# A change to a kernel

A Trainium2 kernel in raw Bass. Each change is traced through the code before it is run; then its result is given, and at the end why.

## The inputs

From the reference program:

~~~python
D_MODEL = 1024
BATCH = 1
SEQ = 1024
DEPTH = 1
N_META = 16
EPS = 1e-6
POOL_WINDOWS = (2, 4, 8, 16)
N_POOL_GROUPS = 4
D_POOL = D_MODEL // 2
POOL_GROUP = D_POOL // N_POOL_GROUPS
N_HEADS = 8
D_LAT = D_MODEL // 8
N_IDX_HEADS = 8
D_IDX = 32
INDEX_SCALE = (N_IDX_HEADS ** -0.5) * (D_IDX ** -0.5)
ATTN_SCALE = D_LAT ** -0.5
Q_BLOCK = 128
TOP_K_MAX = 256
D_CONV = D_MODEL // 2
CONV_WIDTH = 3
N_BRANCH = 3
D_FF = -(-8 * D_MODEL // (3 * 256)) * 256
SPLITS = (D_POOL, N_HEADS * D_LAT, D_LAT, N_IDX_HEADS * D_IDX, D_IDX,
          N_IDX_HEADS, D_CONV, D_CONV, D_CONV, N_BRANCH * D_MODEL)
N_IN = sum(SPLITS)
MEM_LEN = 256
HEAD_DIM = 64
CHUNK = 128
A_GROUPS = 4
A_WIDTH = D_MODEL // 2
A_GROUP_W = A_WIDTH // A_GROUPS
SWA_HEADS = 4
SWA_KV_HEADS = 2
SWA_WIDTH = SWA_HEADS * HEAD_DIM
SWA_KV_WIDTH = SWA_KV_HEADS * HEAD_DIM
WINDOW = 128
MEM_HEADS = 4
MEM_WIDTH = MEM_HEADS * HEAD_DIM
MIX_WIDTH = A_WIDTH + SWA_WIDTH + MEM_WIDTH
N_BUCKETS = 32
NEG = -1e30
def setup_inputs(seed=0):
    out = dict(first_inputs(seed))
    for name, value in second_inputs(seed + 1).items():
        if name != "x":
            out[name + "_2"] = value
    return out
def setup_inputs(seed=0):
    import zlib
    import numpy as np
    out = dict(_drawn_inputs(seed))
    spreads = {}
    factors = {'b_gate': 8.0,
     'kv_norm_g': 3.459,
     'mem_norm_g_2': 8.0,
     'v_norm_g_2': 17.576,
     'v_norm_b_2': 41.808,
     'attn_sinks_2': 129.772,
     'b_spatial_2': 5.51,
     'rel_bias_2': 28.044}
    for name, (base, spread) in spreads.items():
        noise = np.random.default_rng([zlib.crc32(name.encode()), seed]).standard_normal(out[name].shape)
        drawn = base * np.exp(spread * noise) if base else spread * noise
        out[name] = __import__('jax').numpy.asarray(drawn.astype(out[name].dtype))
    for name, factor in factors.items():
        out[name] = (out[name] * factor).astype(out[name].dtype)
    return out
~~~

## The kernel

This version passes the check below. Parts that the changes do not touch are left out, as marked.

~~~python
from contextlib import ExitStack
import numpy as np
import concourse.bass as bass
from concourse import mybir
ALU = mybir.AluOpType
ACT = mybir.ActivationFunctionType
F32 = mybir.dt.float32
F32R = mybir.dt.float32r
P = 128
D = 1024
KD = D // P
S = 1024
META = 16
T = S + META
EPS = 1e-6
# ... lines 16 to 21 left out
BANK = 512
NB = S // P
# ... lines 24 to 26 left out
SWA_SPAN = 3 * P
# ... lines 28 to 43 left out
def linear_plan():
    panels, tiles = [], []
    def panel(key, n_tiles):
        panels.append(key)
        tiles.extend((key, j) for j in range(n_tiles))
# ... lines 49 to 71 left out
    for m in range(KD):
        panel(("g1", m), 2)
    for h in range(2):
        for m in range(KD):
            panel(("wb%d" % h, m), 1)
    for h in range(2):
        for m in range(KD):
            panel(("wo%d" % h, m), 1)
    return panels, tiles
def second_plan():
    panels, ticks = [], []
    def panel(key, n):
        panels.append(key)
        ticks.extend((key, j) for j in range(n))
    for m in range(2):
        panel(("mk", m), 1)
    for m in range(2):
        panel(("mv", m), 1)
    panels += [("au", 0), ("au", 1)]
    ticks += [(("au", m), j) for j in range(2) for m in range(2)]
    for m in range(4):
        panel(("av", m), 2)
    for m in range(2, 4):
        panel(("au", m), 2)
    panel(("sk", 0), 2)
    panel(("sv", 0), 2)
    for m in range(2):
        panel(("sq", m), 2)
    for m in range(2):
# ... lines 101 to 108 stand in the diff
    upper += [("sp", n) for n in range(8)] + [("svt", 0), ("svt", 1)]
    return panels, ticks, upper
def bucket_table():
    table = np.zeros((64, SWA_SPAN), np.float32)
# ... lines 113 to 120 left out
def build(nc, I, out, scratch):
# ... lines 122 to 127 left out
    PANELS2, TICKS2, UPPER = second_plan()
    PB2, L2 = PB, L0
    AT2 = {key: PB2 + n for n, key in enumerate(PANELS2)}
    TICK2 = {key: L2 + n for n, key in enumerate(TICKS2)}
    THROUGH2 = {key: max(n for (k_, _), n in TICK2.items() if k_ == key) + 1 for key in PANELS2 if (key, 0) in TICK2}
# ... lines 133 to 139 stand in the diff
            return THROUGH[p]
        return THROUGH2[PANELS2[p - PB2]]
    q_scratch, g1_scratch, x2_scratch, rb_scratch = scratch["q"], scratch["g1"], scratch["x2"], scratch["rb"]
    h_scratch, as_scratch, wt_scratch, xt_scratch = scratch["h"], scratch["as"], scratch["wt"], scratch["xt"]
    w_in2 = I["w_in_2"][0]
# ... lines 145 to 151 stand in the diff
            w, c = w_in2, {"av": AV2, "au": AU2, "sk": SK2, "sv": SV2, "sq": SQ2, "mq": MQ2, "z": Z2}[kind] + P * m
        return w[:, c:c + P].rearrange("(k p) c -> p k c", p=P)
    w_in = I["w_in"][0]
    def panel_source(key):
        kind, m = key
        cols = {"c": C0, "kw": KI0, "qi": QI0 + P * m, "u": U0 + P * m, "q": Q0 + P * m, "cb": CB0 + P * m,
                "cc": CC0 + P * m, "cu": CU0 + P * m, "g0": G0 + P * m, "g1": G0 + D + P * m, "g2": G0 + 2 * D + P * m}
        if kind in cols:
            w, c = w_in, cols[kind]
        elif kind == "poolw":
            return I["pool_w"][0].rearrange("g c d -> c g d")
        else:
            w, c = I[{"wa": "w_a", "wb0": "w_b", "wb1": "w_b", "wc": "w_c", "wo0": "w_o", "wo1": "w_o"}[kind]][0], P * m
        return w[:, c:c + P].rearrange("(k p) c -> p k c", p=P)
    with ExitStack() as ctx:
        at = [1152]
        def place(name, shape, dt, offset=None):
            if offset is None:
                offset = at[0]
                at[0] += -(-int(np.prod(shape[1:])) * 4 // 32) * 32
            return nc.alloc_sbuf_tensor_at(name, shape, dt, offset=offset)
        def sem(name):
            return ctx.enter_context(nc.semaphore(name))
        x_hi = place("x_hi", [P, KD, T], F32R)
        x_lo = place("x_lo", [P, KD, T], F32R)
        W_RAW = at[0]
        w_raw = place("w_raw", [P, 2, KD * P], F32)
        w_hi = place("w_hi", [P, 2, KD * P], F32R)
        w_lo = place("w_lo", [P, 2, KD * P], F32R)
# ... lines 181 to 186 left out
        RA = at[0]
        at[0] += 4 * 2 * T * 4
        RB = at[0]
# ... lines 190 to 216 left out
        osum = place("osum", [P, 3, NB], F32)
        turn = place("turn", [P, 4], F32)
        ST = at[0]
# ... lines 220 to 308 left out
        n_sq2 = [place("n_sqa", [P, 2, BANK], F32, RA + 24 * S), place("n_sqb", [P, 2, BANK], F32, ST + 8 * S)]
        RS = 1152 + 2 * KD * T * 4 + 6 * KD * P * 4
        x2_s = place("x2_s", [P, 4, S], F32, RA + 16 * S)
        memt_hi = place("memt_hi", [P, KD, MEM], F32R, RS)
        memt_lo = place("memt_lo", [P, KD, MEM], F32R, RS + 8 * S)
        vln_lo = place("vln_lo", [P, NB, BANK], F32R, RA + 16 * S)
        vd_hi = place("vd_hi", [P, NB, 2, P], F32R, RA)
        vd_lo = place("vd_lo", [P, NB, 2, P], F32R, RA + 8 * S)
        kd_hi = place("kd_hi", [P, 2, S], F32R, RA + 16 * S)
        kd_lo = place("kd_lo", [P, 2, S], F32R, RA + 24 * S)
        wy = place("wy", [P, NB, BANK], F32, RA)
        mem_junk = place("mem_junk", [P, 2, D], F32, W_RAW + 16 * S)
        av_s = place("av_s", [P, 4, S], F32, RB)
        vln_hi = place("vln_hi", [P, NB, BANK], F32R, RB + 16 * S)
# ... lines 323 to 326 left out
        x2_tok = place("x2_tok", [P, NB, D], F32, RB)
        yz = place("yz", [P, KD, S], F32, RS)
        mem_tok = place("mem_tok", [P, 2, D], F32, RS + 16 * S)
        kd_f = place("kd_f", [P, 2, S], F32, RS + 16 * S)
        vgb = place("vgb", [P, BANK], F32, RS + 24 * S)
        vbb = place("vbb", [P, BANK], F32, RS + 26 * S)
        bsp = place("bsp", [P, 4, P], F32, RS + 28 * S)
# ... lines 334 to 340 stand in the diff
        mv_lo = place("mv_lo", [P, 2, MEM], F32R, ST + 6 * S)
        bias = place("bias", [P, 4, 2 * P], F32, ST + 8 * S)
        wt_hi = place("wt_hi", [P, 4, P], F32R, ST + 12 * S)
        wt_lo = place("wt_lo", [P, 4, P], F32R, ST + 14 * S)
        vn_s = place("vn_s", [P, 2, BANK], F32, ST + 16 * S)
        mv_f = place("mv_f", [P, 2, MEM], F32, RS + 16 * S)
# ... lines 347 to 351 left out
        z_s = place("z_s", [P, BANK], F32, RS + 32 * S)
        assert ST + 28 * S <= 229344
        fg_row = place("fg_row", [P, D], F32, ST + 24 * S)
        pg = place("pg", [P, D], F32, ST + 12 * S)
        sq_junk = place("sq_junk", [P, 2, BANK], F32, ST + 16 * S)
        ps = ctx.enter_context(nc.psum_tensor("ps", [P, 8, BANK], F32))
# ... lines 358 to 360 left out
        raw_load = [sem("raw_load0"), sem("raw_load1")]
        whi_done, wlo_done, lin_full, pair_full = sem("whi_done"), sem("wlo_done"), sem("lin_full"), sem("pair_full")
# ... lines 363 to 376 left out
        q_load, qhi_done, qlo_done = sem("q_load"), sem("qhi_done"), sem("qlo_done")
# ... lines 378 to 381 left out
        mhi_done, mlo_done, xres_load, h_done = sem("mhi_done"), sem("mlo_done"), sem("xres_load"), sem("h_done")
# ... lines 383 to 392 left out
        zt_done, b_done = sem("zt_done"), sem("b_done")
        mx_step, pn_step, pt_full = sem("mx_step"), sem("pn_step"), sem("pt_full")
        pvg_done = sem("pvg_done")
        os_step, osrt_done = sem("os_step"), sem("osrt_done")
        oa_done, ob_done, pg_load, rb_const = sem("oa_done"), sem("ob_done"), sem("pg_load"), sem("rb_const")
        zg_done, nlo_odd, vn_ready, mx_step2, on_done, sink_done = sem("zg_done"), sem("nlo_odd"), sem("vn_ready"), sem("mx_step2"), sem("on_done"), sem("sink_done")
        x2_store, x2_load, o_store = [sem(f"x2_store{n}") for n in range(4)], sem("x2_load"), [sem(f"o_store{n}") for n in range(4)]
# ... lines 400 to 402 left out
        SCORES = [(b, k0 + ch * w, w, hg) for b in range(NB) for k0, nch, w in pieces(b) for ch in range(nch) for hg in range(2)]
# ... lines 404 to 414 left out
        LOGITS_TO = [sum(4 * len(pieces(b)) for b, _ in GROUPS[:n + 1]) for n in range(len(GROUPS))]
# ... lines 416 to 431 left out
        x2g_done, X2G_0 = wsp_done, 1
# ... lines 433 to 461 left out
        wy_done, WY_0 = cv_in, 32
        wysq_done, WYSQ_0 = sq_done, 9
        ysq_done, YSQ_0 = cv_tap, 12
# ... lines 465 to 486 left out
        yloa_done, YLOA_0 = mlo_done, 2 * KD
        vlnlo_done, VLNLO_0 = pooled_done, 4
        kdlo_done, KDLO_0 = brlo_done, 12
        ylob_done, YLOB_0 = qlo_done, NB
        pv_full, PV_0 = pv_step, CHUNKS_TO[-1]
        up_full, UP_0 = xt_full, 24
        lg_full, LG_0 = pair_full, len(SCORES) + LOGITS_TO[-1]
# ... lines 494 to 513 left out
        UNITS2 = [(b, kind) for b in range(NB) for kind in range(2)]
# ... lines 515 to 584 left out
        def x_source(y):
            prod, k = FIRST[y // 4], y % 4
            return {"P1": mix[:, k, half(0)], "P2": mix[:, 4 + k, half(0)], "P4": mix[:, 4 + k, half(1)], "P7": wdr[:, k, :],
                    "P5": mix[:, 4 + k, half(1)], "P6": mix[:, k, half(1)], "P3": mix[:, 4 + k, half(0)]}[prod]
        def added(z):
            return z if z < 8 else z - 1
        def half(h):
            return slice(BANK * h, BANK * h + BANK)
        SPLIT_STEPS = (3 * HJ + 5, 3 * HJ + 8, 5 * HJ + 5, 5 * HJ + 8, 6 * HJ + 6, 6 * HJ + 9)
        NORMED_AT = 5 * HJ + 9
        PRE_AT = {3: 0, 6: 4, 4: 8, 5: 12}
        def normed_tile(q):
            return (n_st if q < KD else n_st2)[q % 4][:, :]
# ... lines 598 to 603 stand in the diff
            meta, x = I["meta"], I["x"][0]
            sp.dma_start(x_tok[0:META, 0, :], meta).then_inc(x_load[0], 16)
            sp.dma_start(x_tok[META:P, 0, :], x[0:P - META, :]).then_inc(x_load[0], 16)
            for r in range(1, 9):
                sp.dma_start(x_tok[0:tile_rows(r), r, :], x[P * r - META:P * r - META + tile_rows(r), :]).then_inc(x_load[r], 16)
            def load(p, src):
                if p >= 2:
                    sp.wait_ge(wlo_done, p - 1)
                dst = w_raw[:, p % 2, 0:width(p)]
                sp.dma_start(dst.rearrange("p (k c) -> p k c", c=P) if len(src.shape) == 3 else dst, src).then_inc(raw_load[p % 2], 16)
            w_gu, w_dn = I["w_gate_up"][0], I["w_down"][0]
# ... lines 615 to 625 left out
            def load_gate(n):
# ... lines 627 to 629 left out
                sp.dma_start(g1h[:, n % 2, :], g1_scratch[m][:, half(h)]).then_inc(g1_load[n % 2], 16)
# ... lines 631 to 636 left out
            for p, key in enumerate(PANELS):
# ... lines 638 to 690 left out
                if key == ("wo1", 3):
                    for i in range(KD):
                        sp.wait_ge(h_done, i + 1)
                        sp.dma_start(h_scratch[i][:, half(0)], mix[:, i, half(0)]).then_inc(hs_store, 16)
            load_residual(14)
            load_residual(15)
            for m in range(KD):
                sp.wait_ge(h_done, KD + m + 1)
                sp.dma_start(h_scratch[m][:, half(1)], mix[:, m, half(1)]).then_inc(hs1_store, 16)
# ... lines 700 to 730 left out
            for s in range(STEPS):
# ... lines 732 to 760 left out
                if s == 24:
                    sp.wait_ge(rb_const, 4)
                    sp.wait_ge(blk_done, BLK_DONE_0 + M2)
                    sp.dma_start(relb[0:32, 0:4], I["rel_bias_2"]).then_inc(c2_load, 16)
                    sp.dma_start(onehot[:, :], I["bucket_table"]).then_inc(c2_load, 16)
                    sp.dma_start(w_sp[:, :, :], I["w_spatial_2"][0].rearrange("g t s -> t g s")).then_inc(c2_load, 16)
                    sp.dma_start(vgb[:, :], I["v_norm_g_2"][0].partition_broadcast(P)).then_inc(c2_load, 16)
                    sp.dma_start(vbb[:, :], I["v_norm_b_2"][0].partition_broadcast(P)).then_inc(c2_load, 16)
                    sp.dma_start(bsp[:, :, :], I["b_spatial_2"][0].partition_broadcast(P)).then_inc(c2_load, 16)
                    sp.dma_start(sink_n[:, :], I["attn_sinks_2"][0].partition_broadcast(P)).then_inc(c2_load, 16)
                    sp.dma_start(mem_tok[:, :, :], I["mem_2"][0].rearrange("(r p) d -> p r d", p=P)).then_inc(mem_load, 16)
            for key in PANELS2[6:]:
                load(AT2[key], second_source(key))
# ... lines 774 to 777 left out
                if key == ("wout", 2):
                    for n in range(4):
                        sp.wait_ge(x2_store[n], 32)
                    sp.wait_ge(lg_full, LG_0 + len(UNITS2))
                    sp.dma_start(x2_tok[:, :, :], x2_scratch.rearrange("(r p) d -> p r d", p=P)).then_inc(x2_load, 16)
                    sp.wait_ge(pt_full, len(TURN_AT))
                    sp.dma_start(pg[:, :], I["post_norm_g_2"][0].partition_broadcast(P)).then_inc(pg_load, 16)
                    sp.wait_ge(pv_full, PV_0 + len(UNITS2))
                    sp.dma_start(fg_row[:, :], I["final_g"].partition_broadcast(P)).then_inc(x2_load, 16)
# ... lines 787 to 793 stand in the diff
        def _(pe):
            def open_tile(n):
                if n >= 4:
                    pe.wait_ge(*released(*TILES[n - 4]))
# ... lines 798 to 800 left out
            def product(key, rhs_hi, rhs_lo, chunks, kd=KD, extra=None, ready=None, behind=None):
                p = PANEL_AT[key]
                s = p % 2
                pe.wait_ge(wlo_done, p + 1)
                for j, (t0, n) in enumerate(chunks):
                    b = open_tile(TILE_AT[key, j])
                    for k in range(kd):
                        if ready is not None:
                            pe.wait_ge(mlo_done, ready + k + 1)
                        for i, (w, r) in enumerate(((w_hi, rhs_hi), (w_hi, rhs_lo), (w_lo, rhs_hi))):
# ... lines 811 to 816 left out
                    mm.then_inc(lin_full, 1)
# ... lines 818 to 852 left out
            def first_tile(kind, j, group, between=None):
                p = PANEL_AT[kind, 0]
                pe.wait_ge(wlo_done, p + 1)
                pe.wait_ge(xlo_done, KD * group + KD)
                b, (t0, n) = open_tile(TILE_AT[(kind, 0), j]), FULL[j]
                for k in range(KD):
# ... lines 859 to 861 left out
                    if k == KD - 1:
                        mm.then_inc(lin_full, 1)
# ... lines 864 to 875 left out
            for j, (t0, w) in enumerate(FULL):
                b = open_tile(TILE_AT[("csum", 0), j])
                pe.wait_ge(csq_done, j + 1)
                pe.matmul(ps[:, b, 0:w], ones[:, :], c_sq[:, t0:t0 + w], start=True, stop=True).then_inc(lin_full, 1)
# ... lines 880 to 883 left out
            mm.then_inc(lin_full, 1)
# ... lines 885 to 901 left out
            for m in range(4):
                scored_product("u", m, FULL)
                if m == 2:
                    pe.wait_ge(cn_done, 1)
                    for j, (t0, tiles, _) in enumerate(XGROUPS):
# ... lines 907 to 909 left out
                        mm.then_inc(lin_full, 1)
# ... lines 911 to 913 left out
            pe.wait_ge(wlo_done, p + 1)
            for g in range(4):
                pe.wait_ge(pooled_done, g + 1)
                for j, (t0, w) in enumerate(HALF):
# ... lines 918 to 920 left out
                    mm.then_inc(lin_full, 1)
# ... lines 922 to 949 left out
            def dense(i, parts=(0, 1)):
                key, j = BEHIND[i]
                p, n = PANEL_AT[key], TILE_AT[key, j]
                if 0 in parts:
                    pe.wait_ge(wlo_done, p + 1)
# ... lines 955 to 971 left out
                if 1 in parts:
                    mm.then_inc(lin_full, 1)
# ... lines 974 to 1117 left out
            def linear(key, j, rhs_hi, rhs_lo, t0, n, inside=None):
                p = AT2[key]
                at = LIN_AT[key, j]
                pe.wait_ge(wlo_done, p + 1)
# ... lines 1122 to 1131 left out
                mm.then_inc(lin_full, 1)
# ... lines 1133 to 1162 left out
            def both_panels(j, t0):
                at = [LIN_AT[("au", m), j] for m in range(2)]
                for m in range(2):
                    pe.wait_ge(wlo_done, AT2["au", m] + 1)
                    pe.wait_ge(*released2(*LINEAR2[at[m] - 3]))
                for k in range(KD):
                    pe.wait_ge(nlo_odd if k % 2 else nlo_even, 4 * j + k // 2 + 1)
                    for m in range(2):
# ... lines 1171 to 1173 left out
                        if k == KD - 1:
                            mm.then_inc(lin_full, 1)
# ... lines 1176 to 1258 left out
            def logits2(n):
# ... lines 1260 to 1269 left out
                mm.then_inc(lg_full, 1)
# ... lines 1271 to 1278 left out
            def values2(n):
                blk, kind = UNITS2[n]
# ... lines 1281 to 1295 left out
            for n in range(len(UNITS2)):
                if n + 1 < len(UNITS2):
                    logits2(n + 1)
                turn2(n)
# ... lines 1300 to 1324 stand in the diff
        def _(act):
            def split(p):
                if p >= PB2 + len(PANELS2):
                    return
                act.wait_ge(raw_load[p % 2], 16 * (p // 2 + 1))
                if p >= 2:
                    act.wait_ge(lin_full, through(p - 2))
                act.copy(w_hi[:, p % 2, 0:width(p)], w_raw[:, p % 2, 0:width(p)]).then_inc(whi_done, 1)
            def split_behind(key):
                split(PANEL_AT[key] + 2)
            def tile(key, j):
                act.wait_ge(lin_full, TILE_AT[key, j] + 1)
                return tile_bank(key, j)
            for name, row in VEC.items():
                n = int(np.prod(I[name].shape)) // P
                a = I[name]
# ... lines 1341 to 1351 left out
            for gi, (t0, tiles, w) in enumerate(XGROUPS):
# ... lines 1353 to 1360 left out
                act.activation(rstd[0:k, tiles[0]:tiles[-1] + 1], rstd[0:k, tiles[0]:tiles[-1] + 1], ACT.Sqrt).then_inc(rt_done, 1)
# ... lines 1362 to 1400 left out
            for m in range(4):
# ... lines 1402 to 1409 left out
                if m == 1:
                    act.wait_ge(cinv_done, 1)
                    act.activation(c_rs[:, :], c_rs[:, :], ACT.Sqrt).then_inc(crt_done, 1)
# ... lines 1413 to 1498 left out
            def evict(i):
                key, j = BEHIND[i]
                m = key[1]
                if key[0] == "g1":
# ... lines 1503 to 1505 left out
                    act.activation(g1_ring[:, m % 2, half(j)], ps[:, b, :], ACT.Sigmoid, bias=v("b_gate", KD + m)).then_inc(g1_done, 1)
# ... lines 1507 to 1555 left out
            for j, (t0, w) in enumerate(HALF):
                if j:
                    act.wait_ge(lin_full, TILE_AT[("wb1", KD - 1), 0] + 1)
# ... lines 1559 to 1563 left out
            def squares(h, m):
# ... lines 1565 to 1568 left out
                act.activation(n_sq[:, m % 2, :], mix[:, m, half(h)], ACT.Square).then_inc(sqa_done, 1)
# ... lines 1570 to 1594 left out
            def root(h):
                act.wait_ge(nst_step, 2 * h + 2)
                act.activation(nst[:, 4, 4 * h:4 * h + 4], nst[:, 1, 4 * h:4 * h + 4], ACT.Sqrt).then_inc(nrt_done, 1)
# ... lines 1598 to 1651 left out
            def final_squares(z):
                m, h = FINAL[z]
                act.wait_ge(dn_done, 9 + z if z < 8 else 24 if z < 12 else 13 + z)
                for st in range(2):
# ... lines 1656 to 1658 left out
                    act.activation(dst, mix[:, m, half(h)], ACT.Square, scale=v("final_g", m) if st else 1.0).then_inc(sq2_done, 1)
            def tile2(key, j):
                act.wait_ge(lin_full, TICK2[key, j] + 1)
# ... lines 1662 to 1666 left out
            def behind2(key):
                split(AT2[key] + 2)
# ... lines 1669 to 1680 left out
            def final_root(h):
                c = slice(4 * h, 4 * h + 4)
                act.wait_ge(nst_step, 4 + 3 * (h + 1))
                act.activation(nst[:, 4:6, c], nst[:, 1:4:2, c], ACT.Sqrt).then_inc(nrt_done, 1)
# ... lines 1685 to 1715 left out
            for s in range(STEPS):
# ... lines 1717 to 1727 left out
                if s == 3 * HJ + 2:
                    act.wait_ge(mst_step, 2)
                    act.activation(mem_ss[:, :], mem_ss[:, :], ACT.Sqrt).then_inc(mrt_done, 1)
# ... lines 1731 to 1760 left out
            def ln_root(m):
                act.wait_ge(ln_step, 10 * m + 10)
                act.activation(vrs[:, :, :], vrs[:, :, :], ACT.Sqrt).then_inc(lnrt_done, 1)
# ... lines 1764 to 1852 left out
            for kind, hi, done in (("sq", sq_hi, sqhi_done), ("mq", mq_hi, mqhi_done)):
                for m in range(2):
                    for j, (t0, w) in enumerate(HALF):
                        b = tile2((kind, m), j)
                        act.copy(hi[:, m, t0:t0 + w], ps[:, b, :]).then_inc(done, 1)
# ... lines 1858 to 1867 left out
            def exps2(n):
                blk, kind = UNITS2[n]
# ... lines 1870 to 1880 left out
            for n in range(len(UNITS2)):
# ... lines 1882 to 1886 left out
                if n + 1 < len(UNITS2):
# ... lines 1888 to 1890 left out
                if n >= 2 and n % 2 == 0:
                    act.wait_ge(zt_done, n // 2)
                act.copy(z_s[:, 2 * P * (n % 2):2 * P * (n % 2) + 2 * P], ps[:, b, 0:2 * P]).then_inc(zcopy_done, 1)
                if n % 2:
                    act.wait_ge(zcopy_done, ZCOPY_0 + n + 1)
# ... lines 1896 to 1927 stand in the diff
                return tile_bank(key, j)
            dve.wait_ge(rb_const, 2)
            dve.memset(relb[32:33, :], NEG).then_inc(rb_const, 1)
            for gi, (t0, tiles, w) in enumerate(XGROUPS):
# ... lines 1932 to 1937 left out
                dve.tensor_scalar(ss[0:k, a:z], ss[0:k, a:z], 1.0 / D, EPS, ALU.mult, ALU.add).then_inc(ms_done, 1)
                dve.wait_ge(ms_done, gi + 1)
                dve.reciprocal(rstd[0:k, a:z], ss[0:k, a:z]).then_inc(inv_done, 1)
# ... lines 1941 to 1946 left out
            for t0, tiles, w in XGROUPS:
                for c in range(KD):
                    dve.wait_ge(xhi_done, n + 1)
                    dve.scalar_tensor_tensor(out=x_lo[:, c, t0:t0 + w], in0=ps[:, 4 + n % 4, 0:w], scalar=v("norm1_g", c),
# ... lines 1951 to 1959 left out
            for j, (t0, w) in enumerate(FULL):
                dve.wait_ge(lin_full, TILE_AT[("csum", 0), j] + 1)
                dve.tensor_scalar(c_rs[:, t0:t0 + w], ps[:, bank(("csum", 0), j), 0:w], 1.0 / P, EPS, ALU.mult, ALU.add).then_inc(cms_done, 1)
            dve.wait_ge(cms_done, 3)
            dve.reciprocal(c_rs[:, :], c_rs[:, :]).then_inc(cinv_done, 1)
# ... lines 1965 to 2040 left out
            def probabilities(g, h):
                nk = block_keys(GROUPS[g][0])
                dve.wait_ge(exp_done, 4 * g + h + 1)
                dve.reciprocal(inv_sum[:, g % 2, h:h + 1], row_sum[:, g % 2, h:h + 1]).then_inc(inv_step, 1)
# ... lines 2045 to 2052 left out
            def gated_half(h, m):
# ... lines 2054 to 2056 left out
                dve.wait_ge(lin_full, TILE_AT[key, 0] + 1)
# ... lines 2058 to 2062 left out
            def attended(c):
                dve.wait_ge(ofhi_done, OFHI_0 + c + 1)
                dve.tensor_tensor(x_lo[:, c, 0:BANK], o_f[:, c, :], x_hi[:, c, 0:BANK], ALU.subtract).then_inc(oflo_odd, 1)
# ... lines 2066 to 2093 left out
            def mixed_low(j, m):
                dve.wait_ge(mhi_done, KD * j + m + 1)
                dve.tensor_tensor(x_lo[:, m, half(j)], mh[j][:, m, :], x_hi[:, m, half(j)], ALU.subtract).then_inc(mlo_done, 1)
# ... lines 2097 to 2141 left out
            def inverse(h):
                c = slice(4 * h, 4 * h + 4)
                dve.wait_ge(stat_full, h + 1)
                dve.tensor_scalar(nst[:, 0, c], ps[:, 7, c], 1.0 / D, EPS, ALU.mult, ALU.add).then_inc(nst_step, 1)
                dve.wait_ge(nst_step, 2 * h + 1)
                dve.reciprocal(nst[:, 1, c], nst[:, 0, c]).then_inc(nst_step, 1)
# ... lines 2148 to 2163 left out
            for h in range(2):
                for m in range(KD):
# ... lines 2166 to 2168 left out
                    dve.wait_ge(lin_full, TILE_AT[key, 0] + 1)
                    dve.tensor_tensor(mix[:, m, half(h)], ps[:, bank(key, 0), :], xtr[:, n % 4, :], ALU.add).then_inc(h_done, 1)
# ... lines 2171 to 2203 left out
            for k in range(4):
                normalized(12 + k)
                dve.wait_ge(hn_done, HN_DONE_0 + 12 + k + 1)
                dve.tensor_tensor(wdr[:, k, :], mix[:, k, half(0)], mix[:, k, half(1)], ALU.subtract).then_inc(s0_done, 1)
# ... lines 2208 to 2210 left out
            for k in range(4):
                dve.wait_ge(xh_done, 8 + k + 1)
                dve.wait_ge(*low_x(8 + k))
                dve.tensor_tensor(mix[:, 4 + k, half(1)], mix[:, 4 + k, half(1)], mix[:, k, half(1)], ALU.add).then_inc(s0_done, 1)
# ... lines 2215 to 2217 left out
            for k in range(4):
                dve.wait_ge(s0_done, S0_DONE_0 + 4 + k + 1)
                dve.tensor_tensor(mix[:, k, half(1)], mix[:, 4 + k, half(1)], mix[:, k, half(0)], ALU.subtract).then_inc(s0_done, 1)
# ... lines 2221 to 2223 left out
            for k in range(4):
                dve.wait_ge(s0_done, S0_DONE_0 + 8 + k + 1)
                dve.wait_ge(*low_x(4 + k))
                dve.tensor_tensor(mix[:, 4 + k, half(0)], mix[:, 4 + k, half(0)], mix[:, k, half(1)], ALU.subtract).then_inc(s0_done, 1)
# ... lines 2228 to 2256 left out
            def normed_low(q):
                m, (t0, w) = q % KD, HALF[q // KD]
                dve.wait_ge(nhi_done, q + 1)
                dve.tensor_tensor(x_lo[:, m, t0:t0 + w], normed_tile(q), x_hi[:, m, t0:t0 + w], ALU.subtract).then_inc(nlo_odd, 1)
# ... lines 2261 to 2319 left out
            def down_sums(p):
                for f in range(4):
# ... lines 2322 to 2329 left out
                    else:
# ... lines 2331 to 2335 left out
                        dve.tensor_tensor(mix[:, m, half(h)], mix[:, m, half(h)], bank_, ALU.add).then_inc(dn_done, 1)
                        if p == 5:
                            m, h = FINAL[12 + f]
                            dve.wait_ge(pre_done, PRE_DONE_0 + PRE_AT[6] + f + 1)
                            dve.tensor_tensor(mix[:, m, half(h)], mix[:, m, half(h)], bank_, ALU.add).then_inc(dn_done, 1)
            def final_inverse(h, bank_):
                c, step = slice(4 * h, 4 * h + 4), 4 + 3 * h
                dve.wait_ge(stat_full, 2 + h + 1)
                dve.tensor_scalar(nst[:, 0, c], ps[:, bank_, 0:4], 1.0 / D, EPS, ALU.mult, ALU.add).then_inc(nst_step, 1)
                dve.wait_ge(nst_step, step + 1)
                dve.reciprocal(nst[:, 1, c], nst[:, 0, c]).then_inc(nst_step, 1)
                dve.wait_ge(nst_step, step + 2)
                dve.scalar_tensor_tensor(out=nst[:, 2, c], in0=ps[:, bank_, 4:8], scalar=1.0 / D, in1=nst[:, 1, c], op0=ALU.mult, op1=ALU.mult).then_inc(mst_step, 1)
                dve.wait_ge(mst_step, 3 + 3 * h + 1)
                dve.tensor_scalar(nst[:, 2, c], nst[:, 2, c], EPS, None, ALU.add).then_inc(mst_step, 1)
                dve.wait_ge(mst_step, 3 + 3 * h + 2)
                dve.reciprocal(nst[:, 3, c], nst[:, 2, c]).then_inc(nst_step, 1)
# ... lines 2353 to 2376 left out
            for s in range(STEPS):
# ... lines 2378 to 2385 left out
                if s == 3 * HJ + 1:
                    dve.wait_ge(msq_done, 2)
                    dve.tensor_scalar(mem_ss[:, :], mem_ss[:, :], 1.0 / D, EPS, ALU.mult, ALU.add).then_inc(mst_step, 1)
                    dve.wait_ge(mst_step, 1)
                    dve.reciprocal(mem_ss[:, :], mem_ss[:, :]).then_inc(mst_step, 1)
# ... lines 2391 to 2437 left out
            def ln_inverse(m):
                dve.wait_ge(vn_ready, 2 * m + 2)
                dve.tensor_scalar(vrs[:, :, :], bag[:, :, :, 1], EPS, None, ALU.add).then_inc(ln_step, 1)
                dve.wait_ge(ln_step, 10 * m + 9)
                dve.reciprocal(vrs[:, :, :], vrs[:, :, :]).then_inc(ln_step, 1)
# ... lines 2443 to 2463 left out
            dve.wait_ge(vlnlo_done, VLNLO_0 + NB)
# ... lines 2465 to 2471 left out
                dve.tensor_tensor(t, ps[:, ub(("sp", n)), :].rearrange("p (b t) -> p b t", b=4),
                                  bsp[:, g, :].unsqueeze(1).broadcast_to([P, 4, P]), ALU.add).then_inc(sp_sum, 1)
# ... lines 2474 to 2481 left out
            for kind, hi, lo, hi_done, before, lo_done in (("sq", sq_hi, sq_lo, sqhi_done, SQHI_0, sqlo_done), ("mq", mq_hi, mq_lo, mqhi_done, MQHI_0, mqlo_done)):
                for m in range(2):
                    for j, (t0, w) in enumerate(HALF):
                        dve.wait_ge(hi_done, before + 2 * m + j + 1)
                        dve.tensor_tensor(lo[:, m, t0:t0 + w], ps[:, lb((kind, m), j), :], hi[:, m, t0:t0 + w], ALU.subtract).then_inc(lo_done, 1)
# ... lines 2487 to 2489 left out
            def maxima(n):
# ... lines 2491 to 2494 left out
                dve.wait_ge(lg_full, LG_0 + n + 1)
# ... lines 2496 to 2512 left out
            def normed(n):
# ... lines 2514 to 2521 left out
                dve.reciprocal(rs2[:, s_, :], rs2[:, s_, :]).then_inc(pn_step, 1)
# ... lines 2523 to 2528 left out
            for n, (blk, kind) in enumerate(UNITS2):
                if n + 1 < len(UNITS2):
# ... lines 2531 to 2537 left out
                if n + 1 < len(UNITS2):
                    normed(n + 1)
                if n % 2:
                    m, t0 = n // 4, BANK * (n // 2 % 2)
                    dve.wait_ge(zg_done, n // 2 + 1)
                    dve.tensor_tensor(yz[:, m, t0:t0 + BANK], yz[:, m, t0:t0 + BANK], z_s[:, :], ALU.mult).then_inc(zt_done, 1)
                dve.wait_ge(pv_full, PV_0 + n + 1)
                o = ps[:, 3, :].rearrange("p (c u t) -> p c u t", c=2, u=2)
                for u in range(2):
                    y = yz[DH * u:DH * u + DH, 4 + 2 * kind:6 + 2 * kind, P * blk:P * blk + P]
                    dve.tensor_tensor(y, y, o[DH * u:DH * u + DH, :, u, :], ALU.mult).then_inc(pvg_done, 1)
            for m in range(0, KD, 2):
# ... lines 2550 to 2576 stand in the diff
            pool.memset(ones[:, :], 1.0).then_inc(const_ready, 1)
            pool.memset(causal[:, :], 0.0).then_inc(const_ready, 1)
            pool.memset(anti[:, :], 0.0).then_inc(rb_const, 1)
            pool.memset(relb[:, :], 0.0).then_inc(rb_const, 1)
            pool.wait_ge(const_ready, 3)
# ... lines 2582 to 2588 left out
            def split(p):
                if p >= PB2 + len(PANELS2):
                    return
                pool.wait_ge(whi_done, p + 1)
                n = width(p)
                pool.tensor_tensor(w_lo[:, p % 2, 0:n], w_raw[:, p % 2, 0:n], w_hi[:, p % 2, 0:n], ALU.subtract).then_inc(wlo_done, 1)
# ... lines 2595 to 2701 left out
            def attended(c):
                pool.wait_ge(ofhi_done, OFHI_0 + c + 1)
                pool.tensor_tensor(x_lo[:, c, 0:BANK], o_f[:, c, :], x_hi[:, c, 0:BANK], ALU.subtract).then_inc(oflo_even, 1)
# ... lines 2705 to 2727 left out
            def behind2(key):
                split(AT2[key] + 2)
            def normed_low(q):
                m, (t0, w) = q % KD, HALF[q // KD]
                pool.wait_ge(nhi_done, q + 1)
                pool.tensor_tensor(x_lo[:, m, t0:t0 + w], normed_tile(q), x_hi[:, m, t0:t0 + w], ALU.subtract).then_inc(nlo_even, 1)
# ... lines 2734 to 2818 left out
            def with_residual(p, pieces):
                for f in pieces:
# ... lines 2821 to 2827 left out
                    pool.tensor_tensor(mix[:, m, half(h)], mix[:, m, half(h)], src, ALU.add).then_inc(pre_done, 1)
# ... lines 2829 to 2864 left out
            for m in range(2):
                behind2(("au", m))
# ... lines 2867 to 2873 left out
            for m in range(4):
                if m:
                    ln_low(2 * m - 2)
                behind2(("av", m))
# ... lines 2878 to 2880 left out
            behind2(("au", 2))
            ln_low(7)
            behind2(("au", 3))
            behind2(("sk", 0))
            behind2(("sv", 0))
            for kind in ("sq", "mq"):
                for m in range(2):
                    behind2((kind, m))
            pool.wait_ge(kdhi_done, KDHI_0 + 1)
# ... lines 2890 to 2907 stand in the diff
def kernel(**inputs):
    import concourse.bacc as bacc
    from concourse.bass_utils import run_bass_kernel_spmd
    nc = bacc.Bacc("TRN2", target_bir_lowering=False, num_devices=1, dynamic_dma_scratch_size=1024)
    arrays, I = {}, {}
    for name in _INS:
        a = np.ascontiguousarray(inputs[name])
        arrays[f"in_{name}"] = a
        I[name] = nc.dram_tensor(f"in_{name}", a.shape, mybir.dt.from_np(a.dtype), kind="ExternalInput").ap()
    arrays["in_bucket_table"] = bucket_table()
    I["bucket_table"] = nc.dram_tensor("in_bucket_table", (64, SWA_SPAN), F32, kind="ExternalInput").ap()
    out = nc.dram_tensor("out_0", (1, S, D), F32, kind="ExternalOutput").ap()
# ... lines 2920 to 2924 left out
    scratch["x2"] = nc.dram_tensor("x2_scratch", (S, D), F32, kind="Internal").ap()
    scratch["rb"] = nc.dram_tensor("rb_scratch", (4, SWA_SPAN), F32, kind="Internal").ap()
    build(nc, I, out, scratch)
    return run_bass_kernel_spmd(nc, [arrays], core_ids=[0]).results[0]["out_0"]
~~~

## The check

Each version is built for the chip and then run in the instruction-level simulator with its race detector on. The run must end, and the outputs must be finite and agree with the reference within bounds. A version can fail by a data race, a semaphore race, a deadlock, NaN or inf, wrong values, a read of memory that it has not written, or a refusal by the build. The simulator fills memory that was never written with NaN and refuses most reads of bytes that still belong to an earlier tile.

## Change 1, to the kernel above

~~~diff
--- before.py
+++ after.py
@@ -101,8 +101,8 @@
         panel(("mq", m), 2)
     for m in (4, 5, 6, 7, 0, 1, 2, 3):
         panel(("z", m), 2 if m >= 4 else 4)
-    for n in range(2 * KD):
-        panel(("wout", n), NB if n % KD == KD - 1 else int(n < 2 * KD - 2))
+    for k in range(KD):
+        panel(("wout", k), 2 * NB if k == KD - 1 else 0)
     upper = [("mem", n) for n in range(4)] + [("x2", n) for n in range(8)] + [("wsp", 0), ("rb", 0), ("mvt", 0)]
     upper += [("x2", n) for n in range(8, 16)]
     upper += [("av", n) for n in range(8)] + [("flip", 0), ("flip", 1)]
@@ -133,7 +133,7 @@
     UP_AT = {key: n for n, key in enumerate(UPPER)}
     def width(p):
         if p >= PB2:
-            return BANK if PANELS2[p - PB2][0] == "wout" else KD * P
+            return KD * P
         return WIDTH.get(PANELS[p][0], KD * P)
     def through(p):
         if p < PB:
@@ -145,7 +145,7 @@
     def second_source(key):
         kind, m = key
         if kind == "wout":
-            return I["w_out_2"][0][P * (m % KD):P * (m % KD) + P, BANK * (m // KD):BANK * (m // KD) + BANK]
+            return I["w_out_2"][0][P * m:P * m + P, :]
         if kind in ("mk", "mv"):
             w, c = I["w_mem_kv_2"][0], P * m + (MEM if kind == "mv" else 0)
         else:
@@ -334,7 +334,10 @@
         sv_f = place("sv_f", [P, S], F32, RS + 24 * S)
         w_sp = place("w_sp", [P, 4, P], F32, RS + 32 * S)
         onehot = place("onehot", [64, SWA_SPAN], F32, RS + 34 * S)
-        o_s = place("o_s", [P, 4, D], F32, RS)
+        o_s = [place(f"o_s{n}", [P, D], F32, ST + (0, 4, 8, 20)[n] * S) for n in range(4)]
+        wo_at = [RA + 16 * S, RA + 24 * S] + [RS + 8 * S * n for n in range(4)]
+        wo_hi = [place(f"wo_hi{n}", [P, D], F32R, o) for n, o in enumerate(wo_at)]
+        wo_lo = [place(f"wo_lo{n}", [P, D], F32R, o + 4 * S) for n, o in enumerate(wo_at)]
         mk_hi = place("mk_hi", [P, 2, MEM], F32R, ST)
         mk_lo = place("mk_lo", [P, 2, MEM], F32R, ST + 2 * S)
         mv_hi = place("mv_hi", [P, 2, MEM], F32R, ST + 4 * S)
@@ -598,6 +601,11 @@
         def normed_free(q):
             return (nlo_odd if q % 2 else nlo_even), (q - 4) // 2 + 1
         AU_FOR = (4, 4, 6, 8)
+        def out_weights(k):
+            if k < 2:
+                p = AT2["wout", k]
+                return w_hi[:, p % 2, :], w_lo[:, p % 2, :]
+            return wo_hi[k - 2][:, :], wo_lo[k - 2][:, :]
         block = ctx.enter_context(nc.Block())
         @block.sync
         def _(sp):
@@ -787,7 +795,7 @@
             for b in range(NB):
                 sp.wait_ge(oa_done, b + 1)
                 sp.wait_ge(ob_done, b + 1)
-                sp.dma_start(out[0, P * b:P * b + P, :], o_s[:, b % 4, :]).then_inc(o_store[b % 4], 16)
+                sp.dma_start(out[0, P * b:P * b + P, :], o_s[b % 4][:, :]).then_inc(o_store[b % 4], 16)
             for n in range(4):
                 sp.wait_ge(o_store[n], 32)
         @block.tensor
@@ -1300,25 +1308,21 @@
                 linear(("z", n // 4), n % 4, x_hi, x_lo, 2 * P * (n % 4), 2 * P)
                 values2(n)
             def out_step(half, k, b):
-                p = AT2["wout", KD * half + k]
-                for i, (y, w) in enumerate(((x_hi, w_hi), (x_lo, w_hi), (x_hi, w_lo))):
-                    mm = pe.matmul(ps[:, b, :], y[:, k, P * b:P * b + P], w[:, p % 2, 0:BANK],
+                hi, lo = out_weights(k)
+                for i, (y, w) in enumerate(((x_hi, hi), (x_lo, hi), (x_hi, lo))):
+                    mm = pe.matmul(ps[:, b, :], y[:, k, P * b:P * b + P], w[:, half * BANK:half * BANK + BANK],
                                    start=k == 0 and i == 0, stop=k == KD - 1 and i == 2)
                 return mm
-            for half in range(2):
-                for k in range(KD - 2 * half):
-                    pe.wait_ge(wlo_done, AT2["wout", KD * half + k] + 1)
-                    if half == 0:
-                        pe.wait_ge(ylob_done if k % 2 else yloa_done, (YLOB_0 if k % 2 else YLOA_0) + k // 2 + 1)
-                    for b in range(NB):
-                        if half and k == 0:
-                            pe.wait_ge(wy_done, WY_0 + b + 1)
-                        mm = out_step(half, k, b)
-                        if k == KD - 1 or b == NB - 1:
-                            mm.then_inc(lin_full, 1)
-            pe.wait_ge(wlo_done, PB2 + len(PANELS2))
+            for k in range(KD):
+                pe.wait_ge(wlo_done, AT2["wout", k] + 1)
+                pe.wait_ge(ylob_done if k % 2 else yloa_done, (YLOB_0 if k % 2 else YLOA_0) + k // 2 + 1)
+                for b in range(NB):
+                    mm = out_step(0, k, b)
+                    if k == KD - 1:
+                        mm.then_inc(lin_full, 1)
             for b in range(NB):
-                for k in (KD - 2, KD - 1):
+                pe.wait_ge(wy_done, WY_0 + b + 1)
+                for k in range(KD):
                     mm = out_step(1, k, b)
                 mm.then_inc(lin_full, 1)
         @block.scalar
@@ -1896,32 +1900,47 @@
                     act.activation(z_s[:, :], z_s[:, :], ACT.Silu).then_inc(zg_done, 1)
                 if j == 3:
                     behind2(("z", m))
-            act.wait_ge(zt_done, NB)
-            for m in range(KD):
-                if m == 4:
+            def y_high(m):
+                act.wait_ge(zt_done, min(2 * m + 2, NB))
+                if m >= 4:
                     act.wait_ge(pvg_done, 2 * len(UNITS2))
                 act.copy(x_hi[:, m, 0:S], yz[:, m, :]).then_inc(yhi_done, 1)
-            for n in range(KD):
-                behind2(("wout", n))
+            def out_high(k):
+                p = AT2["wout", k]
+                act.wait_ge(raw_load[p % 2], 16 * (p // 2 + 1))
+                if k < 4:
+                    act.wait_ge(lg_full, LG_0 + len(UNITS2))
+                else:
+                    act.wait_ge(yloa_done, YLOA_0 + k // 2)
+                    act.wait_ge(ylob_done, YLOB_0 + k // 2)
+                act.copy(out_weights(k)[0], w_raw[:, p % 2, :]).then_inc(whi_done, 1)
+            for m in range(4):
+                y_high(m)
+            out_high(2)
+            y_high(4)
+            y_high(5)
+            out_high(3)
+            y_high(6)
+            y_high(7)
+            for k in range(4, KD):
+                out_high(k)
             for b in range(NB):
                 act.wait_ge(lin_full, TICK2[("wout", KD - 1), b] + 1)
                 act.copy(wy[:, b, :], ps[:, b, :]).then_inc(wy_done, 1)
             for b in range(NB):
-                behind2(("wout", KD + b))
                 act.wait_ge(wy_done, WY_0 + b + 1)
                 if b >= 2:
                     act.wait_ge(wysq_done, WYSQ_0 + b - 1)
                 act.activation(sq_junk[:, b % 2, :], wy[:, b, :], ACT.Square, accum_out=osum[:, 0, b:b + 1]).then_inc(wysq_done, 1)
             for b in range(NB):
-                act.wait_ge(lin_full, TICK2[("wout", 2 * KD - 1), b] + 1)
+                act.wait_ge(lin_full, TICK2[("wout", KD - 1), NB + b] + 1)
                 if b < 2:
                     act.wait_ge(wysq_done, WYSQ_0 + NB - 1 + b)
                 else:
                     act.wait_ge(ysq_done, YSQ_0 + b - 1)
                 act.activation(sq_junk[:, b % 2, :], ps[:, b, :], ACT.Square, accum_out=osum[:, 1, b:b + 1]).then_inc(ysq_done, 1)
-                if b % 2:
-                    act.wait_ge(os_step, 3 * (b // 2) + 3)
-                    act.activation(osum[:, 2, b - 1:b + 1], osum[:, 2, b - 1:b + 1], ACT.Sqrt).then_inc(osrt_done, 1)
+                act.wait_ge(os_step, 3 * b + 3)
+                act.activation(osum[:, 2, b:b + 1], osum[:, 2, b:b + 1], ACT.Sqrt).then_inc(osrt_done, 1)
         @block.vector
         def _(dve):
             def bank(key, j):
@@ -2550,27 +2569,24 @@
                 dve.wait_ge(yhi_done, YHI_0 + m + 1)
                 dve.tensor_tensor(x_lo[:, m, 0:S], yz[:, m, :], x_hi[:, m, 0:S], ALU.subtract).then_inc(yloa_done, 1)
             dve.wait_ge(pg_load, 16)
-            dve.wait_ge(x2g_done, X2G_0 + NB)
-            for q in range(NB // 2):
-                a, z = 2 * q, 2 * q + 2
-                dve.wait_ge(ysq_done, YSQ_0 + z)
-                dve.wait_ge(wysq_done, WYSQ_0 + z)
-                dve.tensor_tensor(osum[:, 2, a:z], osum[:, 0, a:z], osum[:, 1, a:z], ALU.add).then_inc(os_step, 1)
-                dve.wait_ge(os_step, 3 * q + 1)
-                dve.tensor_scalar(osum[:, 2, a:z], osum[:, 2, a:z], 1.0 / D, EPS, ALU.mult, ALU.add).then_inc(os_step, 1)
-                dve.wait_ge(os_step, 3 * q + 2)
-                dve.reciprocal(osum[:, 2, a:z], osum[:, 2, a:z]).then_inc(os_step, 1)
-                dve.wait_ge(osrt_done, q + 1)
-                dve.wait_ge(ylob_done, YLOB_0 + 4)
-                for b in range(a, z):
-                    if b >= 4:
-                        dve.wait_ge(o_store[b % 4], 16)
-                    dve.scalar_tensor_tensor(out=o_s[:, b % 4, 0:BANK], in0=wy[:, b, :], scalar=osum[:, 2, b:b + 1], in1=pg[:, 0:BANK],
-                                             op0=ALU.mult, op1=ALU.mult).then_inc(on_done, 1)
-                    dve.scalar_tensor_tensor(out=o_s[:, b % 4, BANK:D], in0=ps[:, b, :], scalar=osum[:, 2, b:b + 1], in1=pg[:, BANK:D],
-                                             op0=ALU.mult, op1=ALU.mult).then_inc(on_done, 1)
-                    dve.wait_ge(on_done, 2 * b + 2)
-                    dve.tensor_tensor(o_s[:, b % 4, BANK:D], o_s[:, b % 4, BANK:D], x2_tok[:, b, BANK:D], ALU.add).then_inc(oa_done, 1)
+            for b in range(NB):
+                dve.wait_ge(ysq_done, YSQ_0 + b + 1)
+                dve.wait_ge(wysq_done, WYSQ_0 + b + 1)
+                dve.tensor_tensor(osum[:, 2, b:b + 1], osum[:, 0, b:b + 1], osum[:, 1, b:b + 1], ALU.add).then_inc(os_step, 1)
+                dve.wait_ge(os_step, 3 * b + 1)
+                dve.tensor_scalar(osum[:, 2, b:b + 1], osum[:, 2, b:b + 1], 1.0 / D, EPS, ALU.mult, ALU.add).then_inc(os_step, 1)
+                dve.wait_ge(os_step, 3 * b + 2)
+                dve.reciprocal(osum[:, 2, b:b + 1], osum[:, 2, b:b + 1]).then_inc(os_step, 1)
+                dve.wait_ge(osrt_done, b + 1)
+                if b >= 4:
+                    dve.wait_ge(o_store[b % 4], 16)
+                dve.scalar_tensor_tensor(out=o_s[b % 4][:, 0:BANK], in0=wy[:, b, :], scalar=osum[:, 2, b:b + 1], in1=pg[:, 0:BANK],
+                                         op0=ALU.mult, op1=ALU.mult).then_inc(on_done, 1)
+                dve.scalar_tensor_tensor(out=o_s[b % 4][:, BANK:D], in0=ps[:, b, :], scalar=osum[:, 2, b:b + 1], in1=pg[:, BANK:D],
+                                         op0=ALU.mult, op1=ALU.mult).then_inc(on_done, 1)
+                dve.wait_ge(on_done, 2 * b + 2)
+                dve.wait_ge(x2g_done, X2G_0 + b + 1)
+                dve.tensor_tensor(o_s[b % 4][:, BANK:D], o_s[b % 4][:, BANK:D], x2_tok[:, b, BANK:D], ALU.add).then_inc(oa_done, 1)
         @block.gpsimd
         def _(pool):
             pool.memset(ident[:, :], 0.0).then_inc(const_ready, 1)
@@ -2890,18 +2906,28 @@
             pool.tensor_tensor(kd_lo[:, :, :], kd_f[:, :, :], kd_hi[:, :, :], ALU.subtract).then_inc(kdlo_done, 1)
             for m in (4, 5, 6, 7, 0, 1, 2, 3):
                 behind2(("z", m))
-            for m in range(1, KD, 2):
+            def y_low(m):
                 pool.wait_ge(yhi_done, YHI_0 + m + 1)
                 pool.tensor_tensor(x_lo[:, m, 0:S], yz[:, m, :], x_hi[:, m, 0:S], ALU.subtract).then_inc(ylob_done, 1)
-            for n in range(2 * KD):
-                behind2(("wout", n))
-                if 6 <= n < 14:
-                    pool.wait_ge(x2_load, 32)
-                    pool.tensor_tensor(x2_tok[:, n - 6, :], x2_tok[:, n - 6, :], fg_row[:, :], ALU.mult).then_inc(x2g_done, 1)
+            def out_low(k):
+                p = AT2["wout", k]
+                pool.wait_ge(whi_done, p + 1)
+                pool.tensor_tensor(out_weights(k)[1], w_raw[:, p % 2, :], out_weights(k)[0], ALU.subtract).then_inc(wlo_done, 1)
+            y_low(1)
+            out_low(2)
+            y_low(3)
+            out_low(3)
+            y_low(5)
+            y_low(7)
+            for k in range(4, KD):
+                out_low(k)
+            for b in range(NB):
+                pool.wait_ge(x2_load, 32)
+                pool.tensor_tensor(x2_tok[:, b, :], x2_tok[:, b, :], fg_row[:, :], ALU.mult).then_inc(x2g_done, 1)
             for b in range(NB):
                 pool.wait_ge(x2g_done, X2G_0 + b + 1)
                 pool.wait_ge(on_done, 2 * b + 1)
-                pool.tensor_tensor(o_s[:, b % 4, 0:BANK], o_s[:, b % 4, 0:BANK], x2_tok[:, b, 0:BANK], ALU.add).then_inc(ob_done, 1)
+                pool.tensor_tensor(o_s[b % 4][:, 0:BANK], o_s[b % 4][:, 0:BANK], x2_tok[:, b, 0:BANK], ALU.add).then_inc(ob_done, 1)
 _INS = ["x", "meta", "norm1_g", "w_in", "b_gate", "pool_w", "pool_scale", "w_a", "kv_norm_g", "w_b", "conv_w", "w_c", "w_o",
         "norm2_g", "w_gate_up", "w_down", "final_g", "mem_2", "pre_norm_g_2", "post_norm_g_2", "mem_norm_g_2",
         "w_in_2", "w_mem_kv_2", "v_norm_g_2", "v_norm_b_2", "w_spatial_2", "b_spatial_2", "attn_sinks_2", "rel_bias_2", "w_out_2"]
~~~

### Trace

1. The hunks in order.
   - `second_plan`: eight "wout" panels replace sixteen. Only k = 7 has ticks, 2*NB = 16 of them.
   - `width`: every second-layer panel is KD*P = 1024 wide.
   - `second_source`: a wout panel is 128 full rows of `w_out_2`.
   - Placements: `o_s` becomes four 4 KiB tiles at ST + 0, 4, 8 and 20 S. Six `wo_hi`/`wo_lo` pairs go to RA+16S, RA+24S and RS + 0, 8, 16, 24 S.
   - `out_weights`: k = 0, 1 use the `w_hi`/`w_lo` slots, and k >= 2 use `wo_*[k-2]`.
   - SP: the store source is `o_s[b % 4]`.
   - PE: half 0 runs k-outer, then half 1 runs per bank.
   - ACT: `y_high` and `out_high` are interleaved, and the square root is per block.
   - DVE: the output tail goes per block, with `os_step` and `osrt_done`.
   - Pool: `y_low` and `out_low` are interleaved, then x2 scaling.

2. Panel shape. `w_out_2[0]` has MIX_WIDTH = 512+256+256 = 1024 rows of D = 1024. The source is [128, 1024], 2-D, so `load` writes plain `w_raw[:, p % 2, 0:1024]`. Shapes match.

3. Ticks. `lin_full` gains 8 in half 0 (at k = 7, b = 0..7) and 8 in half 1. ACT waits on `TICK2[("wout", 7), b] + 1` and then `NB + b`, which matches. Panels k < 7 have no entry in THROUGH2. Does anything look them up? `through(p - 2)` is called only in the ordinary `split`. The last `behind2` calls are z 2 and z 3, which split wout 0 and 1 and look up z 2 and z 3. Closed.

4. Weight residency. wout 0 and 1 fill the two `w_hi`/`w_lo` slots, and no later split writes them. `w_raw` still rotates: `load(p)` waits for `wlo_done >= p - 1`, meaning panel p-2 has been split low. That low split waited for `whi_done` and so for the high copy. For wout 4 this is `out_low(2)`. Closed.

5. Could the interleaving deadlock? SP loads wout 2, then waits for `lg_full`, `pt_full` and `pv_full` totals, all produced in the unit loops. ACT's `out_high(2)` needs that load and `lg_full`. `y_high(4)` needs 32 counts of `pvg_done` from the DVE unit loop. `out_high(3)` needs load 3, which waits for wout 1's low part, split by Pool in its z loop. Pool's `y_low(1)` needs two `yhi_done` counts and `out_low(2)` follows `out_high(2)`. No cycle appears.

6. `x_hi` is overwritten by `y_high(0)` after only `zt_done >= 2`. Could PE still be reading it for z tiles? ACT is past its unit loop, in which it copied the tile of every unit to `z_s`; the wait that fetches that bank is in lines left out. The copied tile is the z product, so the last z matmul precedes it. For m = 3 the wait is 8, and for m >= 4 there is also `pvg_done`. The yz values are complete: row m < 4 receives its gates at n = 4m+1 and 4m+3, count 2m+2. Closed.

7. `wo_*[0]` and `[1]` at RA+16S..RA+32S cover `kd_hi` and `kd_lo`. Their reader is the local logits. `out_high(k)` for k < 4 waits for `lg_full >= LG_0 + 16`. The low parts follow `whi_done`. The end, RA+32768, is below RB = RA+33280, and `wy` ends at RA+16S. Closed.

8. `wo_*[2..5]` lie over `yz`. Row m of yz is at RS + 4S*m bytes. By k:
   - k = 4: hi over yz row 0, lo over row 1.
   - k = 5: hi over row 2, lo over row 3.
   - k = 6: hi at RS+16S over row 4, lo over row 5.
   - k = 7: hi at RS+24S over row 6, lo over row 7.

   The odd rows are read low by Pool itself, and high by ACT, before the matching `whi_done`, for which `out_low(k)` waits. The even rows are read by DVE: `dve.tensor_tensor(x_lo[:, m, 0:S], yz[:, m, :], ...)` with `yloa_done`, m = 0, 2, 4, 6.

9. Does `act.wait_ge(yloa_done, YLOA_0 + k // 2)` cover those reads?
   - k = 4: waits for 2, row 0 needs 1.
   - k = 5: waits for 2, row 2 needs 2.
   - k = 6: waits for 3, row 4 needs 3.
   - k = 7: waits for 7 // 2 = 3, row 6 needs 4.

   At k = 7 the wait is met once DVE has finished rows 0, 2 and 4. The copy into `wo_hi[5]` may then write RS+24S..RS+28S while DVE reads `yz[:, 6, :]`.

10. Is there another path from DVE's fourth low split to `out_high(7)`? Its `raw_load` comes from SP's load of wout 7, which waits for wout 5's `wlo_done`. That comes from Pool after `y_low(7)`, which waits only for `yhi_done`, an ACT count. `out_low(5)` waits for `whi_done`. ACT's earlier waits reach `yloa_done` 3 at most. `ylob_done` is Pool's. PE does wait for count 4 at k = 6, but ACT waits for no PE result between there and `out_high(7)`. SP's wout 2 waits touch no `yloa_done`; lines 774 to 777 are not printed. Engines run independently and synchronize only through semaphores, as the Trainium skill's architecture overview states. The two accesses are unordered.

11. How close in time? DVE's row 6 starts when `yhi_done` reaches 7, while ACT goes on with row 7, three weight copies and the wait for further loads. The read would normally finish first, so values may come out right. The missing order stays visible to a race detector that follows semaphores.

12. PE banks. Half 0 starts each bank at k = 0 and sweeps banks inside each k, one group per bank. The first start follows `yloa_done` 1, behind DVE's whole unit loop and, through `yhi_done`, ACT's. Half 1's k = 0 in bank b waits for `wy_done` b+1, the copy out of that bank. Closed.

13. Tail. For b = 0, ACT squares, DVE makes `os_step` 1, 2, 3, ACT roots on 3, and DVE waits for `osrt_done` 1. For b = 4 the counts are 15 and 5, and `o_s[0]` waits for `o_store[0]` 16. For b = 7 they are 24 and 8. No cycle. `x2_tok` is read after `x2g_done` b+1 in both adders.

14. `o_s` at ST + 0, 4, 8 S covers mk, mv and bias, last used in the unit phase, which ended before the wout products. `pg` is at 12S, `sq_junk` at 16S and `fg_row` at 24S: disjoint. The owners of ST+20S..24S are in left-out lines.

15. Weighing. Panel counts, ticks, banks and the tail agree. The riskiest access, `wo_hi[5]` over yz row 6, is short by one count in `k // 2`, and no printed path supplies the order. The forecast is a data race between ACT's write and DVE's read.

Verdict before the run: it fails with a data race (chance of passing: 14 in 100).

### Result

The version failed with a data race.

~~~text
RaceCondition: Single-core race (core 0)
WRITE(wo_hi5_215) without proper synchronization with prior op READ(yz_197) which is DVE instruction #2516, but this WRITE is only synchronized with DVE instructions through #2515.
Prior Instruction I-21636 : DVE TensorTensor wait:S[mhi_done]>=23 out=[dt.float32r@x_lo_50_set+6240:[[8320, 128], [1, 1024]]] in=[dt.float32@yz_197_set+6144:[[8192, 128], [1, 1024]], dt.float32r@x_hi_49_set+6240:[[8320, 128], [1, 1024]]] op=AluOpType.subtract  update:S[mlo_done]++1
Current Instruction I-17637 : ACT TensorCopy wait:S[qlo_done]>=11 out=[dt.float32r@wo_hi5_215_set:[[1024, 128], [1, 1024]]] in=[dt.float32@w_raw_51_set:[[2048, 128], [1, 1024]]]  update:S[whi_done]++1
~~~

## Trying a fix

Step 9 found this fault. READ `yz_197` at offset 6144 is row 6; its fourth `mlo_done` count is `yloa_done` 4. WRITE `wo_hi5_215` is `out_high(7)`, whose `k // 2` waits for 3. The `ylob_done` wait, `qlo_done` 11, misses row 7 by one too.

~~~diff
--- before.py
+++ after.py
@@ -1912,6 +1912,6 @@
                     act.wait_ge(lg_full, LG_0 + len(UNITS2))
                 else:
-                    act.wait_ge(yloa_done, YLOA_0 + k // 2)
-                    act.wait_ge(ylob_done, YLOB_0 + k // 2)
+                    act.wait_ge(yloa_done, YLOA_0 + k // 2 + 1)
+                    act.wait_ge(ylob_done, YLOB_0 + k // 2 + 1)
                 act.copy(out_weights(k)[0], w_raw[:, p % 2, :]).then_inc(whi_done, 1)
             for m in range(4):
~~~

The waits become 3, 3, 4, 4 for k = 4 to 7, against needs of 1, 2, 3, 4, so every even row is read before its high weights land, and every odd row before its low ones. All four counts arise from `y_high(0)` to `y_high(7)`, issued before `out_high(4)`, and Pool's `y_low(7)` precedes `out_low(4)`, so no cycle forms. The main remaining risk is a hidden fault at ST+20S, whose owners are not printed. Chance of passing: 83 in 100.

The patched version passed the check.

The run confirms that the fault is cured in the simulator; the patched version was not run on a chip. The waits of 3, 3, 4, 4 exceed the needs of 1, 2, 3, 4 before k = 7, so for k = 4 to 6 the patch orders more than the overwritten rows require. The cause's "misses row 7 by one too" is no second fault: ACT copies over even rows, and Pool's `out_low(7)` waits for ACT's `whi_done`, which follows SP's load of wout 7, which waits for wout 5's `wlo_done`, an increment that Pool makes after `y_low(7)`. No run tested the `ylob_done` line alone.

## Why change 1 failed

The deciding rule comes from the Trainium skill's architecture overview: engines synchronize only through semaphores. On a chip no wait would hold the copy back until the read of row 6 has ended either, so `x_lo` row 6 could be computed from weight values; the read may also finish first, so damage is possible but not certain. Before the change the wout weights stayed in the `w_hi`/`w_lo` slots. `o_s`, then at RS, was written by DVE after its own reads and a wait for `YLOB_0 + 4`.

The trace in hindsight. Step 9 decided it by tabulating the count each k waits for against the row it overwrites. Step 10 rightly looked for another path and found none; it noted unprinted SP lines, and the result settles that they give no order. Step 6 leaned on an unprinted bank wait, and step 14 left the owners of ST+20S to ST+24S open; the pass of the patched version leaves neither with a reported fault in the simulator. Step 11's view that values may come out right was not tested. The trace named no second fault, and the patched version showed none.

To carry over. When a write reuses a buffer that another engine may still be reading row by row, list for each write the rows it covers and the semaphore counts that show the reads of those rows have ended; check every index, since `k // 2` fitted k = 4 to 6 and missed only k = 7.
